# A change to a kernel

A Trainium2 kernel in raw Bass. Each change is traced through the code before it is run; then its result is given, and at the end why.

## The inputs

From the reference program:

~~~python
D_MODEL = 1024
BATCH = 1
SEQ = 512
DEPTH = 1
N_HEADS = 8
N_KV_GROUPS = 2
GROUP_SIZE = N_HEADS // N_KV_GROUPS
HEAD_DIM = 64
NSA_WIDTH = N_HEADS * HEAD_DIM
KV_WIDTH = N_KV_GROUPS * HEAD_DIM
CMP_STRIDE = 16
CMP_BLOCK = 2 * CMP_STRIDE
CMP_HIDDEN = 256
SEL_BLOCK = 64
SEL_PER_CMP = SEL_BLOCK // CMP_STRIDE
N_SELECT = 16
WINDOW = 512
Q_BLOCK = 128
LRU_WIDTH = 512
LRU_BLOCKS = 8
LRU_BLOCK_DIM = LRU_WIDTH // LRU_BLOCKS
CONV_WIDTH = 4
LRU_C = 8.0
N_BUCKETS = 32
MAX_DISTANCE = 128
N_BRANCHES = 2
EPS = 1e-6
NEG = -1e30
FORCE_SCORE = 1e9
IN_SIZES = (NSA_WIDTH, 6 * KV_WIDTH, NSA_WIDTH, 3 * N_HEADS, LRU_WIDTH, LRU_WIDTH, N_BRANCHES * D_MODEL)
D_IN = NSA_WIDTH + 6 * KV_WIDTH + NSA_WIDTH + 3 * N_HEADS + LRU_WIDTH + LRU_WIDTH + N_BRANCHES * D_MODEL
M_HEADS = 4
M_HEAD_DIM = 128
M_WIDTH = M_HEADS * M_HEAD_DIM
CHUNK = 64
D_HEADS = 4
D_HEAD_DIM = 64
D_V_DIM = 2 * D_HEAD_DIM
D_WIDTH = D_HEADS * D_V_DIM
ROPE_THETA = 500000.0
ROPE_DIM = D_HEAD_DIM // 4
def setup_inputs(seed=0):
    out = dict(first_inputs(seed))
    for name, value in second_inputs(seed + 1).items():
        if name != "x":
            out[name + "_2"] = value
    return out
def setup_inputs(seed=0):
    import zlib
    import numpy as np
    out = dict(_drawn_inputs(seed))
    spreads = {}
    factors = {'q_norm_gain': 7.312,
     'k_norm_gain': 5.484,
     'cmp_b1': 7.085,
     'lru_ba': 8.0,
     'lru_bx': 8.0,
     'norm1_w_2': 6.824,
     'b_igate_2': 64.0,
     'conv_b_2': 57.942,
     'mlstm_norm_w_2': 5.03,
     'q_norm_w_2': 8.0,
     'k_norm_w_2': 8.0,
     'lam_q1_2': 64.0,
     'lam_k1_2': 64.0,
     'lam_q2_2': 8.0,
     'lam_k2_2': 8.0,
     'subln_w_2': 4.897,
     'norm2_w_2': 2.866,
     'b_rg_2': 6.79,
     'b_re_2': 5.318}
    for name, (base, spread) in spreads.items():
        noise = np.random.default_rng([zlib.crc32(name.encode()), seed]).standard_normal(out[name].shape)
        drawn = base * np.exp(spread * noise) if base else spread * noise
        out[name] = __import__('jax').numpy.asarray(drawn.astype(out[name].dtype))
    for name, factor in factors.items():
        out[name] = (out[name] * factor).astype(out[name].dtype)
    return out
~~~

## The kernel

This version passes the check below. Parts that the changes do not touch are left out, as marked.

~~~python
import numpy as np
import concourse.bass as bass
from concourse import mybir
F32 = mybir.dt.float32
I32 = mybir.dt.int32
U32 = mybir.dt.uint32
ALU = mybir.AluOpType
ACT = mybir.ActivationFunctionType
AX = mybir.AxisListType
S, D = 512, 1024
NT = 4
NEG = -1e30
# ... lines 13 to 19 left out
def constants():
# ... lines 21 to 23 left out
    parts["ident"] = (p == f)
# ... lines 25 to 60 left out
    def __init__(self, sem, step=1):
        self.sem, self.step, self.n, self.values = sem, step, 0, {}
    def up(self, *name):
        self.n += self.step
        self.values[name] = self.n
        return self.sem, self.step
    def at(self, *name):
        return self.sem, self.values.get(name, 0)
# ... lines 69 to 91 left out
    def wait_ge(self, sem, value):
        if self.seen.get(str(sem), 0) < value:
            self.e.wait_ge(sem, value)
            self.seen[str(sem)] = value
# ... lines 96 to 110 left out
def build(nc, A, out, CD, COFF, CSMALL):
    counts = []
    def sig(*names, step=1):
        made = [Count(nc.alloc_semaphore(n), step) for n in names]
        counts.extend(made)
        return made if len(made) > 1 else made[0]
    def sbuf(name, n):
        return nc.alloc_sbuf_tensor(name, [128, n], F32).ap()
    K = sbuf("K", CSMALL)
# ... lines 120 to 127 left out
    AN = sbuf("AN", AR)
# ... lines 129 to 137 left out
    def k(name):
        o, n = COFF[name]
        return K[:, o:o + n]
    xs = X.rearrange("p (i d) -> p i d", i=NT)
    hT = HT.rearrange("p (c t) -> p c t", c=8)
    ident, ones = k("ident"), k("ones")
# ... lines 144 to 215 left out
    MISC = AN[:, 21984:22552]
# ... lines 217 to 224 left out
    LM, LINE = AN[:, 18944:20992], AN[:, 8704:10752]
    flip, flips = MISC[:, 0:128], MISC[:, 128:256]
# ... lines 227 to 237 left out
    ACC = [MISC[:, 0:256], MISC[:, 256:512]]
# ... lines 239 to 241 left out
    xn2 = AN[:, 0:4096].rearrange("p (i d) -> p i d", i=NT)
    o = 0
    QM = area(2048).rearrange("p (c t) -> p c t", c=4)
    KM = area(2048).rearrange("p (c t) -> p c t", c=4)
    VA = area(4 * 516).rearrange("p (i h d) -> p i h d", i=4, h=4)
    OM = area(2048).rearrange("p (i d) -> p i d", i=4)
    QDR = area(2048).rearrange("p (i d) -> p i d", i=4)
    KDR = area(2048).rearrange("p (i d) -> p i d", i=4)
    VD = area(2048).rearrange("p (i d) -> p i d", i=4)
    QKDo = o
    QDT = area(2048).rearrange("p (c t) -> p c t", c=4)
    KDT = area(2048).rearrange("p (c t) -> p c t", c=4)
    PB2 = [area(512) for _ in range(4)]
    PT2 = [area(512) for _ in range(2)]
    CV = [area(516) for _ in range(2)]
    IG, LF, MR, CUM = (AN[0:4, QKDo + 512 * n:QKDo + 512 * (n + 1)] for n in range(4))
    MT2 = AN[:, QKDo:QKDo + 4096].rearrange("p (i c t) -> p c i t", i=4, c=8)
    TA, TB_ = PB2[0][0:4, :], PB2[1][0:4, :]
    ONE4 = PB2[2][0:4, :]
    EM = ONE4
    RA = [PB2[3], PT2[0], PT2[1], CV[0]]
    CI = CV[1][0:4, 0:512]
    SQ2 = VD.rearrange("p i d -> p (i d)")
    RT = [AN[:, QKDo + 2048 + 256 * n:QKDo + 2048 + 256 * (n + 1)].rearrange("p (i h f) -> p i h f", i=4, h=8)
          for n in range(4)]
    omf = OM.rearrange("p i d -> p (i d)")
    CB = [omf[:, 0:1030], WIQ[:, 3072:4102]]
    HM, HD = QDR, KDR
    kdr = KDR.rearrange("p i d -> p (i d)")
    WB = [kdr[:, 1280:1792], PB2[0]]
    SB = [kdr[:, 0:1280], omf[:, 0:1280]]
    SB2 = [CV[0][:, 0:512], CV[1][:, 0:512]]
    HMT, HDT = QM, KM
    half_t = [hT[:, 4 * a:4 * a + 4, 256 * b:256 * b + 256] for a in range(2) for b in range(2)]
    TS = [X[:, 1024 * n:1024 * n + 1024].rearrange("p (c t) -> p c t", c=4) for n in range(4)]
    WH = [[W[s][:, 1024 * x:1024 * x + 1024].rearrange("p (c f) -> p c f", c=4) for x in range(3)] for s in range(2)]
    WS = [[AN[:, QKDo + 5120 + 1536 * n + 512 * x:QKDo + 5632 + 1536 * n + 512 * x].rearrange("p (c f) -> p c f", c=4)
           for x in range(3)] for n in range(2)]
    WS0 = [[a[:, x, :].rearrange("p (c f) -> p c f", c=4) for x in range(3)] for a in (KM, QM)]
    P1C, U2, U3, U4 = ([SQ2[:, 1024 * n + 256 * x:1024 * n + 256 * x + 256] for n in range(2)] for x in range(4))
    offs = [0, 512, 896, 1152]
    msc = 128.0 ** -0.5
    o = 0
    smn[0] = mark
    XN = area(4096).rearrange("p (i d) -> p i d", i=4)
    XG = [XN[:, i, :] for i in range(4)]
    YO = [area(1024), GBC[:, 0:1024]]
    WR = area(8 * 36).rearrange("p (c n) -> p c n", c=8)
    LG = area(4 * 36).rearrange("p (i n) -> p i n", i=4)
    O1, O2 = (area(128).rearrange("p (i n) -> p i n", i=4) for _ in range(2))
    WRS = area(8 * 36).rearrange("p (c n) -> p c n", c=8)
    RBS = area(36)
    assert o <= 6160
    XGT = [HT[:, 1024 * n:1024 * n + 1024].rearrange("p (c t) -> p c t", c=8) for n in range(2)]
    AG = [HT[:, 2048 + 256 * n:2304 + 256 * n] for n in range(2)]
    AA = [HT[:, 2560 + 256 * n:2816 + 256 * n] for n in range(2)]
    AT = [HT[:, 3072 + 256 * n:3328 + 256 * n].rearrange("p (c t) -> p c t", c=2) for n in range(2)]
    XT3 = [HT[:, 0:2048].rearrange("p (i c t) -> p i c t", i=4, c=4),
           HT[:, 2048:3072].rearrange("p (i c t) -> p i c t", i=2, c=4)]
    R4, EL, TQ, EM2 = (YO[0][:, 32 * n:32 * n + 32] for n in range(4))
    PRE = [YO[0][:, 128 + 32 * n:160 + 32 * n] for n in range(NT)]
    TM = HT[:, 1152:1280].rearrange("p (i n) -> p i n", i=4)
    CH, CW = ([HT[:, a + 128 * n:a + 128 * n + 128].rearrange("p (i n) -> p i n", i=4) for n in range(2)] for a in (3072, 3328))
    RH = HT[:, 3584:4096].rearrange("p (n i r) -> p n i r", n=2, i=4)
    WE = [AN[:, a:a + 4096] for a in (6160, 10256, 18448)] + W[0:3] + [AN[:, 14352:18448], X, W[3]]
    NE = len(WE)
    outr = out.rearrange("a s d -> (a s) d")
    assert mark + 700 < 2700
    RB = small(36)
    LX = small(16).rearrange("p (i n) -> p i n", i=4)
    SS2, BS = small(8), small(4)
    G1, G2, G3, E1, E2, PGT = (small(4) for _ in range(6))
    CNT = small(32)
    RNK = small(8)
    MODP = small(16).rearrange("p (k c) -> p k c", k=2)
    TID, WPL = small(32).bitcast(U32), small(32)
    W0, W1 = small(4), small(4)
    EID, EF, XT, XE, TC, BASE = small(16), small(16), small(32), small(32), small(32), small(32)
    eidi = EID.bitcast(I32)
    FLAG = small(1)
# ... lines 322 to 329 stand in the diff
    x_out = sig("x_half0_out", "x_half1_out", step=16)
    ring = sig(*[f"ring{i}_in" for i in range(4)], step=16)
    last_in = sig("last_chunks0_in", "last_chunks4_in", step=16)
    exp_in = sig(*[f"expert{i}_in" for i in range(NE)], step=16)
    mod_out, mod_back = sig("mod_out", "mod_back", step=16)
    part_in = sig("ada_half0_in", "ada_half1_in", step=16)
    b1_in = sig("b1_in", step=16)
    stage_in = sig(*[f"stage{i}_in" for i in range(4)], step=16)
    xg_in = sig(*[f"xg{i}_in" for i in range(4)], step=16)
    yo_out = sig(*[f"yo{i}_out" for i in range(2)], step=16)
    ones_set, norm_act, norm_dve = sig("ones_set", "norm_act", "norm_dve")
    hn_act, hn_dve, conv_dve, cmp_act, cmp_dve = sig("hn_act", "hn_dve", "conv_dve", "cmp_act", "cmp_dve")
    spl_act, spl_dve, rope_act, rope_dve = sig("spl_act", "spl_dve", "rope_act", "rope_dve")
    lru_act, lru_dve, gate_act = sig("lru_act", "lru_dve", "gate_act")
    sel_act, sel_dve = sig("sel_act", "sel_dve")
    max_dve = sig("max_dve")
    ada_dve, mod_dve = sig("ada_dve", "mod_dve")
    sg_act, mt_dve = sig("sigmoid_act", "mt_dve")
    res_dve, on_act, on_dve = sig("res_dve", "on_act", "on_dve")
    if_act, if_dve = sig("if_act", "if_dve")
    rot_act, rot_dve = sig("rot_act", "rot_dve")
    qk_dve, qk_act, set_dve = sig("qk_dve", "qk_act", "set_dve")
    set_act = sig("set_act")
    mw_dve, mw_act, den_act, den_dve, hm_act = sig("mw_dve", "mw_act", "den_act", "den_dve", "hm_act")
    dmax_dve, dexp_act, diff_dve, hd_act = sig("dmax_dve", "dexp_act", "diff_dve", "hd_act")
    om_act, om_dve = sig("om_act", "om_dve")
    rt_act, rt_dve = sig("rt_act", "rt_dve")
    moe_act, more_dve = sig("moe_act", "more_dve")
# ... lines 358 to 371 stand in the diff
                ("conv_w", A["conv_w"].rearrange("j (r c) -> (j r) c", c=128), 16),
                ("conv_b", r128(A["conv_b"]), 4), ("lru_ba", r128(A["lru_ba"]), 4),
                ("lru_bx", r128(A["lru_bx"]), 4), ("lam", r128(A["lru_lambda"]), 4),
                ("b1", A["cmp_b1"].rearrange("k (r c) -> (k r) c", c=128), 4),
                ("pe", A["cmp_pe"].rearrange("k (j u) d -> (k j) (u d)", u=2), 32)):
            pool.dma_start(ROWA[n:n + cnt, :], src).then_inc(*rows_in.up())
            n += cnt
        for src, cnt in ((A["q_norm_gain"].rearrange("(a d) -> a d", a=1), 1), (A["k_norm_gain"], 3)):
            for half in range(2):
                pool.dma_start(ROWA[n:n + cnt, 64 * half:64 * half + 64], src).then_inc(*rows_in.up())
            n += cnt
        pool.dma_start(ROWA[n:n + 8, :], A["c_2"].rearrange("a (r c) -> (a r) c", c=128)).then_inc(*rows_in.up())
        n = 0
        for src, cnt in (
                (A["norm1_w_2"].rearrange("a (r c) -> (a r) c", c=128), 8),
                (A["norm2_w_2"].rearrange("a (r c) -> (a r) c", c=128), 8),
                (A["conv_w_2"].rearrange("a j (r c) -> (a j r) c", c=128), 32),
                (A["conv_b_2"].rearrange("a (r c) -> (a r) c", c=128), 8),
                (A["subln_w_2"], 1), (A["mlstm_norm_w_2"][0], 4),
                (A["b_ada_2"].rearrange("a (r c) -> (a r) c", c=128), 48)):
            pool.dma_start(ROWB[n:n + cnt, :], src).then_inc(*rows_in.up())
            n += cnt
        for kk in range(2):
            pool.dma_start(w2c[:, kk], A["cmp_w2"][kk].rearrange("(c p) d -> p c d", p=128)).then_inc(*w2c_in.up())
        pool.dma_start(POSI.bitcast(I32), A["positions_2"].rearrange("a (i p) -> p (a i)", p=128),
                       allow_slow_non_contiguous=True).then_inc(*small_in.up())
        for n, nm in enumerate(("q_norm_w_2", "k_norm_w_2")):
            pool.dma_start(QKW[:, 64 * n:64 * n + 64],
                           bass.AP(A[nm].tensor, A[nm].offset, [[0, 128], [1, 64]])).then_inc(*small_in.up())
        for n, nm in enumerate(("lam_q1_2", "lam_k1_2", "lam_q2_2", "lam_k2_2")):
            pool.dma_start(LQ[0:1, 64 * n:64 * n + 64], A[nm]).then_inc(*small_in.up())
        for n, nm in enumerate(("b_igate_2", "b_fgate_2")):
            pool.dma_start(BIF[0:4, n:n + 1], A[nm].rearrange("a h -> h a"),
                           allow_slow_non_contiguous=True).then_inc(*small_in.up())
# ... lines 406 to 412 stand in the diff
                u = B.take(0, 8, "xT", i, q)
                wp.wait_ge(*u.free)
                wp.wait_ge(*norm_dve.at("xn", i))
                for c4 in range(4):
                    t = pe.transpose(u.ap[:, tile(c4)], xn1[:, i, tile(4 * q + c4)], ident)
                t.then_inc(*u.filled)
    def act_norm(act, wa):
        def turned(i):
            u = B.use("xT", i, 1)
            wa.wait_ge(*B.use("gain").out)
            wa.wait_ge(*u.full)
            for c4 in range(4):
                t = act.activation(hT[:, 4 + c4, tile(i)], u.ap[:, tile(c4)], ACT.Identity, scale=NGC[:, 4 + c4:5 + c4])
            t.then_inc(*u.read)
        for i in range(NT):
# ... lines 428 to 437 stand in the diff
    def dve_norm(dve, wd):
        dve.memset(REL[32:33, :], 1.0).then_inc(*ones_set.up())
        u = B.use("gain")
        wd.wait_ge(*u.full)
        dve.tensor_copy(NGC, u.ap[:, 0:8]).then_inc(*u.read)
        def turned(i):
            u = B.use("xT", i, 0)
            wd.wait_ge(*B.use("gain").out)
            wd.wait_ge(*u.full)
            dve.tensor_tensor(hT[:, 0:4, tile(i)], u.ap.rearrange("p (c t) -> p c t", c=4), fv(NGC[:, 0:1], [[1, 4], [0, 128]]),
                              ALU.mult).then_inc(*u.read)
        for i in range(NT):
            wd.wait_ge(*norm_act.at("root", i))
            dve.reciprocal(RS[:, i:i + 1], RS[:, i:i + 1]).then_inc(*norm_dve.up("rs", i))
            wd.wait_ge(*norm_dve.at("rs", i))
            dve.tensor_scalar(xn1[:, i, :], xs[:, i, :], RS[:, i:i + 1], None, ALU.mult).then_inc(*norm_dve.up("xn", i))
            if i:
                turned(i - 1)
        turned(3)
    def wait_hT(w, i):
        w.wait_ge(*B.use("xT", i, 0).out)
        w.wait_ge(*B.use("xT", i, 1).out)
    def pe_line(pe, wp):
        for j in range(4):
            u = B.take(0, 8, "line", j)
# ... lines 463 to 469 stand in the diff
            u = B.use("line", j)
            wd.wait_ge(*u.full)
            dve.tensor_copy(LINE[0:8, j * 512:(j + 1) * 512], u.ap[0:8, :]).then_inc(*u.read)
    def pool_line(pool, wg):
        for j in range(4):
            wg.wait_ge(*B.use("line", j).out)
        pool.dma_start(scr.rearrange("h a n -> h (a n)"), LINE[0:8, :]).then_inc(*line_out.up())
        wg.wait_ge(*line_out.at())
        pool.dma_start(REV.rearrange("p (h k) -> p h k", h=8),
                       bass.AP(scr.tensor, 1024 + 256, [[1, 128], [2048, 8], [1, 256]])).then_inc(*line_back.up())
        for r in range(4):
            pool.dma_start(BCT[31 * r:31 * r + 31],
                           bass.AP(scr.tensor, 2048 * r, [[16, 31], [4 * 2048, 2], [1, 512]])).then_inc(*line_back.up())
    def pe_bias(pe, wp):
        for j in range(4):
            u = B.take(0, 8, "b2", j)
            wp.wait_ge(*u.free)
            wp.wait_ge(*line_back.at())
            pe.matmul(u.ap, flip, REV[:, j * 512:(j + 1) * 512], start=True, stop=True).then_inc(*u.filled)
        for i in range(NT):
            u = B.take(0, 8, "bc", i)
            wp.wait_ge(*u.free)
            for g in range(2):
                t = pe.matmul(u.ap[:, g * 124:(g + 1) * 124], BCT[0:124, g, tile(i)], flips[0:124, 0:124], start=True, stop=True)
            t.then_inc(*u.filled)
    def pe_cols(pe, wp):
        u = B.take(0, 8, "cols")
        wp.wait_ge(*u.free)
        wp.wait_ge(*rows_in.at())
# ... lines 499 to 505 stand in the diff
            act.activation(B2[:, 2 * j:2 * j + 2, :].rearrange("p h k -> p (h k)"), u.ap, ACT.Copy, scale=-1.0).then_inc(*u.read)
        for i in range(NT):
            u = B.use("bc", i)
# ... lines 509 to 515 stand in the diff
        dve.tensor_copy(COLB[:, 0:nB], u.ap[:, 128:128 + nB]).then_inc(*u.read)
    def sp_kvq(sp, ws):
        sp.dma_start(wv(0, 8, 512), wsrc(w1in, 512, 512)).then_inc(*ring[0].up("kv"))
        sp.dma_start(wv(3, 8, 280)[:, :, 0:256], wsrc(w1in, 1024, 256)).then_inc(*ring[3].up("kw"))
        sp.dma_start(wv(3, 8, 280)[:, :, 256:280], wsrc(w1in, 1792, 24)).then_inc(*ring[3].up("kw"))
        sp.dma_start(wv(1, 8, 512), wsrc(w1in, 0, 512)).then_inc(*ring[1].up("q"))
        sp.dma_start(wv(2, 8, 512), wsrc(w1in, 1816, 512)).then_inc(*ring[2].up("u"))
    def pe_tokens(pe, wp, name, slot, nw, tiles=range(NT)):
        for i in tiles:
            u = B.take(0, 8, name, i)
            wp.wait_ge(*u.free)
            wp.wait_ge(*ring[slot].at(name))
            wait_hT(wp, i)
            for c in range(8):
                t = pe.matmul(u.ap[:, 0:nw], hT[:, c, tile(i)], wv(slot, 8, nw)[:, c, :], start=c == 0, stop=c == 7)
            t.then_inc(*u.filled)
    def act_kv(act, wa):
        for i in range(NT):
            u = B.use("kv", i)
            wa.wait_ge(*u.full)
            act.activation(KVD[:, i], fv(u.ap, [[64, 4], [0, 2], [1, 64]]), ACT.Copy)
            wa.wait_ge(*B.use("xT", 3, 0).out)
            act.activation(KV[:, i, 0:256], u.ap[:, 256:512], ACT.Copy).then_inc(*u.read)
    def act_q(act, wa):
        for i in range(NT):
            u = B.use("q", i)
            wa.wait_ge(*u.full)
            wa.wait_ge(*B.use("bc", 3).full)
            act.activation(QR[:, i, :].rearrange("p (r g d) -> p g r d", r=4, g=2),
                           u.ap.rearrange("p (g r d) -> p g r d", g=2, r=4), ACT.Copy).then_inc(*u.read)
    def act_kw(act, wa, tiles):
        for i in tiles:
            u = B.use("kw", i)
            wa.wait_ge(*u.full)
            act.activation(KV[:, i, 256:512], u.ap[:, 0:256], ACT.Copy)
            act.activation(SG[:, i, :], u.ap[:, 256:280], ACT.Copy).then_inc(*u.read)
    def act_headnorm(act, wa):
        wa.wait_ge(*B.use("q", 3).out)
        wa.wait_ge(*line_back.at())
        act.activation(SQ, QR.rearrange("p i d -> p (i d)"), ACT.Square).then_inc(*hn_act.up("q"))
        wa.wait_ge(*B.use("kw", 3).out)
        wa.wait_ge(*B.use("cols").out)
        for j, o0 in enumerate((0, 256)):
            act.activation(GBC[:, 512 * j:512 * j + 512].rearrange("p (i d) -> p i d", i=4), KV[:, :, o0:o0 + 128],
                           ACT.Square).then_inc(*hn_act.up("k", j))
        wa.wait_ge(*hn_dve.at("sum", 1))
        act.activation(HR, HS, ACT.Sqrt, bias=eps, scale=1.0 / 64).then_inc(*hn_act.up("root"))
    def dve_headnorm(dve, wd):
        wd.wait_ge(*hn_act.at("q"))
        dve.tensor_reduce(HS[:, 0:32], SQ.rearrange("p (n d) -> p n d", d=64), AX.X, ALU.add)
        for j in range(2):
            wd.wait_ge(*hn_act.at("k", j))
            dve.tensor_reduce(HS[:, 32 + 8 * j:40 + 8 * j], GBC[:, 512 * j:512 * j + 512].rearrange("p (n d) -> p n d", d=64),
                              AX.X, ALU.add).then_inc(*hn_dve.up("sum", j))
        wd.wait_ge(*hn_act.at("root"))
        dve.reciprocal(HR, HR).then_inc(*hn_dve.up("r"))
        wd.wait_ge(*hn_dve.at("r"))
        qv = QR.rearrange("p i (h d) -> p (i h) d", d=64)
        dve.tensor_tensor(qv, qv, fv(HR[:, 0:32], [[1, 32], [0, 64]]), ALU.mult).then_inc(*hn_dve.up("q"))
        for j, o0 in enumerate((0, 256)):
            v = KV[:, :, o0:o0 + 128].rearrange("p i (g d) -> p i g d", g=2)
            for g in range(2):
                rv = fv(HR[:, 32 + 8 * j + g:33 + 8 * j + g], [[2, 4], [0, 64]])
                dve.tensor_tensor(v[:, :, g, :], v[:, :, g, :], rv, ALU.mult).then_inc(*hn_dve.up("k", j, g))
        dve.tensor_scalar(QG, ca["qg"], -0.125, None, ALU.mult).then_inc(*hn_dve.up("qg"))
    def pool_bd(pool, wg):
        wg.wait_ge(*conv_dve.at("bd0"))
        for n, wn in enumerate(("lru_wa", "lru_wx")):
            v = A[wn].rearrange("(m q) d e -> q d m e", q=2)
            for q in range(2):
                pool.dma_start(BD[64 * q:64 * q + 64, n, :, 64 * q:64 * q + 64], v[q]).then_inc(*bd_in.up())
    def pe_u(pe, wp, ms):
        for m in ms:
            u = B.take(0, 8, "u", m)
            wp.wait_ge(*u.free)
            wp.wait_ge(*ring[2].at("u"))
            for c in range(8):
                t = pe.matmul(u.ap, wv(2, 8, 512)[:, c, tile(m)], hT[:, c, :], start=c == 0, stop=c == 7)
            t.then_inc(*u.filled)
    def act_u(act, wa, ms):
# ... lines 596 to 619 left out
    def pe_blocks(pe, wp):
        for kk in range(2):
            for g in range(2):
# ... lines 623 to 625 left out
                for i in range(NT):
                    t = pe.transpose(u.ap[:, tile(i)], KVD[:, i, 2 * kk + g].rearrange("p u d -> p (u d)"), ident)
                t.then_inc(*u.filled)
    def pe_turns(pe, wp):
        for r in range(4):
# ... lines 631 to 633 left out
            for i in range(NT):
                t = pe.transpose(u.ap[:, tile(i)], QR[:, i, tile(r)], ident)
            t.then_inc(*u.filled)
        for j, o0 in enumerate((0, 256)):
# ... lines 638 to 640 left out
            for i in range(NT):
                t = pe.transpose(u.ap[:, tile(i)], KV[:, i, o0:o0 + 128], ident)
# ... lines 643 to 690 left out
    def pe_turn_hidden(pe, wp):
# ... lines 692 to 694 left out
        for hc in range(2):
            t = pe.transpose(u.ap[:, tile(hc)], HIDT[:, tile(hc)], ident)
        t.then_inc(*u.filled)
    def pe_cmp(pe, wp):
        for kk in range(2):
            u = B.take(0, 8, "cmp", kk)
            wp.wait_ge(*u.free)
            wp.wait_ge(*w2c_in.at())
# ... lines 703 to 734 left out
    def pe_gates(pe, wp):
# ... lines 736 to 738 left out
        pe.transpose(u.ap[:, 0:31], KCN[0:31, :], ident[0:31, 0:31]).then_inc(*u.filled)
        for m in range(4):
            for n in range(2):
# ... lines 742 to 744 left out
                wp.wait_ge(*bd_in.at())
# ... lines 746 to 774 left out
    def dve_scalars(dve, wd):
# ... lines 776 to 794 left out
        wd.wait_ge(*small_in.at())
# ... lines 796 to 844 left out
    def pe_compressed(pe, wp, i, x):
# ... lines 846 to 857 left out
        elif 2 < ph < 5:
# ... lines 859 to 861 left out
            for h4 in range(4):
                t = pe.transpose(u.ap[0:31, tile(h4)], scv[:, 4 * (ph - 3) + h4, :], ident)
# ... lines 864 to 884 left out
    def pe_ada(pe, wp, p):
# ... lines 886 to 890 left out
        if kind in (2, 5):
            p0 = 32 * (kind // 3)
            wp.wait_ge(*bars_in.at())
# ... lines 894 to 901 left out
    def pe_attention(pe, wp):
        for step in range(STEPS):
# ... lines 904 to 924 left out
            if 0 <= step - 4 < NU:
# ... lines 926 to 929 left out
                for j in range(i + 1):
                    t = pe.transpose(u.ap[:, tile(j)], PU[(step - 4) % 5][:, tile(j)], ident)
# ... lines 932 to 940 left out
    av_pe, sc_dve, sc_pool = sig("values_pe", "scale_dve", "scale_pool")
# ... lines 942 to 1050 left out
        for step in range(STEPS):
# ... lines 1052 to 1077 left out
        for step in range(NU + 2):
# ... lines 1079 to 1127 left out
        for step in range(STEPS):
# ... lines 1129 to 1211 left out
        for step in range(3, 32):
# ... lines 1213 to 1244 left out
    def act_merge1(act, wa):
        for n, kind in enumerate((2, 5)):
            wa.wait_ge(*B.use("pT", NU - 1).full)
            wa.wait_ge(*av_pe.at(28))
            act.dma_start(BAR[32 * n:32 * n + 1, :], A["b_ada_2"][:, kind * 1024:(kind + 1) * 1024]).then_inc(*bars_in.up())
        for step in range(32):
# ... lines 1251 to 1264 left out
        for step in range(32):
# ... lines 1266 to 1300 left out
    def pe_turn_x(pe, wp, name, xn, i):
        for q in range(2):
# ... lines 1303 to 1305 left out
            for c4 in range(4):
                t = pe.transpose(u.ap[:, tile(c4)], xn[:, i, tile(4 * q + c4)], ident)
# ... lines 1308 to 1386 left out
    win2_pool, win2_dve = sig("halves_pool", "halves_dve")
# ... lines 1388 to 1490 left out
    def pe_tokens2(pe, wp, name, slot, i, lo=0, hi=8):
# ... lines 1492 to 1518 left out
    def pe_block2(pe, wp):
# ... lines 1520 to 1523 left out
        for n, name in enumerate(("i", "f")):
# ... lines 1525 to 1527 left out
            for i in range(NT):
                t = pe.transpose(u.ap[0:4, tile(i)], IFT[:, i, 4 * n:4 * n + 4], ident)
# ... lines 1530 to 1539 left out
        for j in range(4):
            pe.transpose(u.ap[:, 4 * j:4 * j + 4], CI[:, tile(j)], ident[0:4, 0:4])
            t = pe.transpose(u.ap[:, 16 + 4 * j:20 + 4 * j], EM[:, tile(j)], ident[0:4, 0:4])
        t.then_inc(*u.filled)
        for n, src in enumerate((QDR, KDR)):
            for h in range(4):
# ... lines 1546 to 1548 left out
                for i in range(NT):
                    t = pe.transpose(u.ap[:, tile(i)], src[:, i, tile(h)], ident)
# ... lines 1551 to 1555 left out
    def act_block2(act, wa):
# ... lines 1557 to 1564 left out
        wa.wait_ge(*small_in.at())
# ... lines 1566 to 1697 left out
    def pe_mlstm(pe, wp):
        for h in range(5):
            if h < 4:
                for j in range(4):
# ... lines 1702 to 1704 left out
                    pe.matmul(u.ap[:, 0:n], fv(ident[0:4, h:h + 1], [[0, 128]]), RA[j][0:4, 128 * j:512],
# ... lines 1706 to 1788 left out
    def pe_turn_h(pe, wp, name, src, i, ready):
# ... lines 1790 to 1792 left out
        for c in range(4):
            t = pe.transpose(u.ap[:, tile(c)], src[:, i, tile(c)], ident)
# ... lines 1795 to 1826 left out
    dav_pe = sig("dvalues_pe")
# ... lines 1828 to 1831 left out
    def pe_diff(pe, wp):
        for step in range(ND + 3):
# ... lines 1834 to 1845 left out
            if 0 <= step - 2 < ND:
# ... lines 1847 to 1850 left out
                for j in range(i + 1):
                    t = pe.transpose(u.ap[:, tile(j)], PB2[(step - 2) % 4][:, tile(j)], ident)
# ... lines 1853 to 1863 left out
        for step in range(ND + 3):
# ... lines 1865 to 1907 left out
        for step in range(ND + 3):
# ... lines 1909 to 1967 left out
    win_act, win_dve, win_pool = sig("win_act", "win_dve", "win_pool")
# ... lines 1969 to 2135 left out
    def act_wr(act, wa):
        wa.wait_ge(*B.use("mv", 3, 3).full)
        wa.wait_ge(*hd_act.at(3, 3))
        act.dma_start(WR[:, :, 0:4], A["w_rg_2"][0].rearrange("(c p) n -> p c n", p=128)).then_inc(*wr_in.up())
        act.dma_start(WR[:, :, 4:36], A["w_re_2"][0].rearrange("(c p) n -> p c n", p=128)).then_inc(*wr_in.up())
        act.dma_start(RB[:, 0:4], bass.AP(A["b_rg_2"].tensor, A["b_rg_2"].offset, [[0, 128], [1, 4]])).then_inc(*wr_in.up())
        act.dma_start(RB[:, 4:36], bass.AP(A["b_re_2"].tensor, A["b_re_2"].offset, [[0, 128], [1, 32]])).then_inc(*wr_in.up())
    def pe_router_bias(pe, wp):
        u = B.take(6, 7, "lgb")
        wp.wait_ge(*u.free)
        wp.wait_ge(*wr_in.at())
# ... lines 2147 to 2150 left out
    def dve_router_bias(dve, wd):
        wd.wait_ge(*wr_in.at())
# ... lines 2153 to 2166 left out
    def pe_turn_x3(pe, wp, i, q):
# ... lines 2168 to 2170 left out
        for c4 in range(4):
            t = pe.transpose(u.ap[:, tile(c4)], xs[:, i, tile(4 * q + c4)], ident)
# ... lines 2173 to 2183 left out
    pre_pool = sig("pre_pool")
# ... lines 2185 to 2391 left out
    more_pe = sig("more_pe")
# ... lines 2393 to 2432 left out
    def sp_expert(sp, ws, m, halves=(0, 1)):
# ... lines 2434 to 2514 left out
    def pe_turn_in(pe, wp, e):
        for q in range(2):
# ... lines 2517 to 2519 left out
            for c4 in range(4):
                t = pe.transpose(u.ap[:, tile(c4)], fv(XG[e % 4][:, 4 * q + c4:4 * q + c4 + 1], [[8, 128]]), ident)
            t.then_inc(*u.filled)
    def pe_turn_act(pe, wp, e):
# ... lines 2524 to 2526 left out
        for c in range(2):
            t = pe.transpose(u.ap[:, tile(c)], fv(AA[e % 2][:, c:c + 1], [[2, 128]]), ident)
# ... lines 2529 to 2730 left out
        wp = Waits(pe)
# ... lines 2732 to 2765 left out
        wa = Waits(act)
# ... lines 2767 to 2799 left out
        wd = Waits(dve)
# ... lines 2801 to 2847 left out
def program(nc, shapes):
# ... lines 2849 to 2853 left out
    CD = nc.dram_tensor("in_constants", table.shape, F32, kind="ExternalInput").ap()
    out = nc.dram_tensor("out_0", (1, S, D), F32, kind="ExternalOutput").ap()
    build(nc, A, out, CD, off, n)
# ... lines 2857 to 2869 left out
~~~

## The check

Each version is built for the chip and then run in the instruction-level simulator with its race detector on. The run must end, and the outputs must be finite and agree with the reference within bounds. A version can fail by a data race, a semaphore race, a deadlock, NaN or inf, wrong values, a read of memory that it has not written, or a refusal by the build. The simulator fills memory that was never written with NaN and refuses most reads of bytes that still belong to an earlier tile.

## Change 1, to the kernel above

~~~diff
--- before.py
+++ after.py
@@ -322,8 +322,8 @@
     flagi = small(1).bitcast(I32)
     COL, ROW, WHOLE, NONE_ = (small(8) for _ in range(4))
     x_in = sig(*[f"x{i}_in" for i in range(NT)], step=16)
-    consts_in, gain_in, line_in, rows_in, w2c_in, small_in, bd_in, bars_in, wr_in = sig(
-        "consts_in", "gain_in", "line_in", "rows_in", "w2c_in", "small_in", "bd_in", "bars_in", "wr_in", step=16)
+    consts_in, gain_in, line_in, rows_in, w2c_in, small_in, bd_in, bars_in, wr_in, more_in = sig(
+        "consts_in", "gain_in", "line_in", "rows_in", "w2c_in", "small_in", "bd_in", "bars_in", "wr_in", "more_constants_in", step=16)
     line_out, line_back, xn_out = sig("line_out", "line_back", "xn_out", step=16)
     x_spilled = sig(*[f"x{i}_spilled" for i in range(NT)], step=16)
     x_back = sig(*[f"x{i}_back" for i in range(NT)], step=16)
@@ -358,14 +358,13 @@
     def sp_x(sp, ws):
         for i in range(NT):
             sp.dma_start(xs[:, i, :], A["x"][0, tile(i), :]).then_inc(*x_in[i].up())
+        sp.dma_start(LM[0:33, :], CD[0:33, CSMALL:CSMALL + 2048]).then_inc(*line_in.up())
+        sp.dma_start(MISC[:, 0:256], CD[:, CSMALL + 2048:CSMALL + 2304]).then_inc(*line_in.up())
+        sp.dma_start(K[:, 129:CSMALL], CD[:, 129:CSMALL]).then_inc(*more_in.up())
     def act_loads(act, wa):
-        act.dma_start(K[:, 0:129], CD[:, 0:129]).then_inc(*consts_in.up("ident"))
+        act.dma_start(K[:, 0:129], CD[:, 0:129]).then_inc(*consts_in.up())
         act.dma_start(NG[0:8, :], r128(A["norm_gain"])).then_inc(*gain_in.up())
         act.dma_start(REL[0:32, :], A["rel_bias"]).then_inc(*line_in.up())
-    def act_more_loads(act, wa):
-        act.dma_start(LM[0:33, :], CD[0:33, CSMALL:CSMALL + 2048]).then_inc(*line_in.up())
-        act.dma_start(MISC[:, 0:256], CD[:, CSMALL + 2048:CSMALL + 2304]).then_inc(*line_in.up())
-        act.dma_start(K[:, 129:CSMALL], CD[:, 129:CSMALL]).then_inc(*consts_in.up())
     def pool_loads(pool, wg):
         n = 0
         for name, src, cnt in (
@@ -406,7 +405,7 @@
     def pe_norm(pe, wp):
         u = B.take(0, 8, "gain")
         wp.wait_ge(*gain_in.at())
-        wp.wait_ge(*consts_in.at("ident"))
+        wp.wait_ge(*consts_in.at())
         pe.transpose(u.ap[:, 0:8], NG[0:8, :], ident[0:8, 0:8]).then_inc(*u.filled)
         for i in range(NT):
             for q in range(2):
@@ -428,10 +427,8 @@
             wa.wait_ge(*x_in[i].at())
             act.activation(xn1[:, i, :], xs[:, i, :], ACT.Square, accum_out=SS[:, i:i + 1]).then_inc(*norm_act.up("sum", i))
             wa.wait_ge(*norm_act.at("sum", i))
-            wa.wait_ge(*consts_in.at("ident"))
+            wa.wait_ge(*consts_in.at())
             act.activation(RS[:, i:i + 1], SS[:, i:i + 1], ACT.Sqrt, bias=eps, scale=1.0 / D).then_inc(*norm_act.up("root", i))
-            if i == 1:
-                act_more_loads(act, wa)
             if i:
                 turned(i - 1)
         turned(3)
@@ -463,7 +460,7 @@
             wp.wait_ge(*u.free)
             wp.wait_ge(*line_in.at())
             wp.wait_ge(*ones_set.at())
-            wp.wait_ge(*consts_in.at())
+            wp.wait_ge(*more_in.at())
             pe.matmul(u.ap[0:8, :], REL[0:33, :], LM[0:33, j * 512:(j + 1) * 512], start=True, stop=True).then_inc(*u.filled)
     def dve_line(dve, wd):
         for j in range(4):
@@ -499,7 +496,7 @@
         pe.transpose(u.ap[:, 0:nA], ROWA[0:nA, :], ident[0:nA, 0:nA])
         pe.transpose(u.ap[:, 128:128 + nB], ROWB[0:nB, :], ident[0:nB, 0:nB]).then_inc(*u.filled)
     def act_bias(act, wa):
-        wa.wait_ge(*consts_in.at())
+        wa.wait_ge(*more_in.at())
         for j in range(4):
             u = B.use("b2", j)
             wa.wait_ge(*u.full)
@@ -509,7 +506,7 @@
             wa.wait_ge(*u.full)
             act.activation(BC[:, i].rearrange("p h c -> p (h c)"), u.ap[:, 0:248], ACT.Copy).then_inc(*u.read)
     def dve_cols(dve, wd):
-        wd.wait_ge(*consts_in.at())
+        wd.wait_ge(*more_in.at())
         u = B.use("cols")
         wd.wait_ge(*u.full)
         dve.tensor_copy(COLA[:, 0:nA], u.ap[:, 0:nA])
~~~

### Trace

1. The diff, hunk by hunk.
- Names: one more step-16 semaphore, `more_in` ("more_constants_in"). Ten targets, ten strings.
- `sp_x`: after four `xs` loads, SP also issues LM[0:33] (`line_in`), MISC[:, 0:256] (`line_in`) and K[:, 129:CSMALL] (`more_in`).
- `act_loads`: K[:, 0:129] now increments `consts_in` without a name. `act_more_loads` is deleted.
- `pe_norm`: `consts_in.at("ident")` becomes `consts_in.at()`.
- `act_norm`: the same rename, and the call at `i == 1` is removed.
- `pe_line`, `act_bias`, `dve_cols`: `consts_in.at()` becomes `more_in.at()`.

2. Semaphore values of the constants. Before, `consts_in` went to 16 ("ident") and then to 32 (unnamed). Now one DMA raises it, so `at()` is 16. `more_in` also has one DMA and `at()` is 16. The Trainium skill's DMA page says only the full 16 means the data has landed, and that two DMAs in flight on one semaphore can meet an intermediate threshold between them. Does a wait at 16 still face a second DMA? None remains on `consts_in` in the printed code, and `more_in` has only the K load. Both waits are unambiguous.

3. Is an old name still read? `at("ident")` would return `values.get(name, 0)`, a wait for 0. The printed uses were in `pe_norm` and `act_norm`, and both now say `at()`. Nothing printed still asks for "ident". A forgotten `at()` that meant the whole table would now cover only columns 0 to 128. The printed whole-table waits are `pe_line`, `act_bias` and `dve_cols`, all three converted.

4. Columns needed early. `pe_norm` reads `ident[0:8, 0:8]` and then the full `ident` after `consts_in.at()`. The ACT square root reads `eps`. The old code waited only for the K[:, 0:129] load before the same reads, and that load is unchanged in extent: 128 identity columns plus one. These reads sit under the same 16 increments of the same DMA as before. The K[:, 129:] load writes disjoint columns.

5. Value of `line_in`. Writers: REL on ACT (+16), LM on SP (+16), MISC on SP (+16), total 48. Before, the three were all on ACT, total 48. `pe_line` executes `wp.wait_ge(*line_in.at())`. With the total 48, every one of the three DMAs must have posted all its increments, whichever queue issued it and in whatever order they completed. Completion order across queues is not used.

6. Does `at()` give 48 in the emitted code? `up` does `self.n += self.step; self.values[name] = self.n`, and `at` reads the latest stored value. PE waits on ACT's, DVE's and Pool's counts, so values must be known before some blocks are emitted. If a second pass reset `n` and overwrote `values` while emitting SP before PE and PE before ACT, `line_in.at()` could read 32 in PE, leaving REL uncovered. Formerly a single engine raised this count, so that partial value could not appear at a block emitted before ACT. The replay and the order of the blocks stand in left-out lines (about 2700 to 2869). This remains the one place the page cannot settle; no printed line shows a partial read.

7. First reads of LM, REL and MISC. `pe_line` for j = 0 reads REL[0:33] and LM[0:33, 0:512] after `line_in` 48, `ones_set` (row 32 of REL) and `more_in` 16. For j = 3 it reads columns 1536 to 2047 of LM. `flip` and `flips` are MISC[:, 0:256], read by `pe_bias` on the same PE queue after `pe_line`, so the wait at 48 precedes them. `act_bias` writes B2 and BC from PSUM after `u.full`.

8. LM and MISC now land at the very start. Could they hit bytes in use by the norm? LM is AN columns 18944 to 20991; MISC's first 256 are 21984 to 22239. The place of `xn1` is left out. Formerly ACT issued these DMAs after `root 1`, before `turned(0)`, with no wait for PE's transposes of `xn1[:, 0]` and none for DVE's `tensor_scalar` into `xn1[:, 1]`; ACT's own Squares of tiles 2 and 3 also followed without waiting for them. An overlap with any tile of `xn1` would have been an unordered access under that placement too. The same reasoning covers hT, whose `turned` writes came after the issue. What ran before the issue on ACT was only the Squares of tiles 0 and 1, SS, RS, and the loads of K, NG and REL. SS, RS, NG and REL are still used after the old issue point: the reciprocal of RS, REL in `pe_line`. NG is read by PE unordered with that issue. So the earlier time meets no earlier user that the old time excluded.

9. Waits lost with the removed call. The issue used to follow `x_in[0..1]`, `norm_act` sum 0 and 1, and `consts_in` 16. The last protected the shared `consts_in` counter; its separate counter now does that job. The x waits protected nothing these DMAs write. The destinations are first written by these DMAs at the kernel's start, so there is no prior reader to wait for among the printed lines.

10. Neighbours on the queues. SP issues without waits: four x loads, three new loads, then the ring loads in `sp_kvq`. SP depends on nothing here, so no cycle can form. ACT loses three issues; `act_bias` waits for `more_in`, raised by SP unconditionally. DVE in `dve_cols` likewise. No deadlock.

11. Legality. SP plain copies are F32 to F32 from DRAM to SBUF, with no cast. Partition dimensions are 33, 128 and 128 with contiguous rows; 33 rows give few descriptors, far below 65,535. One more semaphore is allocated; the total cannot be formed from the printed lines, but growth is one.

12. Later readers of `ones` and other K columns relied on PE, ACT or DVE having passed the full-table wait. Each of those three still passes a wait for the same DMA at the same point. Pool's printed code reads no K columns.

13. Weighing. No certain fault appears. The riskiest access is PE's read of REL and LM in `pe_line`, with `line_in` now raised from two queues; `wp.wait_ge(*line_in.at())` at 48 closes it, provided the unseen replay gives the total. Were that value 32, the result would be a wait that different increments can meet. The forecast is a pass.

Verdict before the run: it passes the check (chance of passing: 80 in 100).

### Result

The version passed the check.

## Why change 1 passed

A near version failed with a semaphore race:

~~~text
SemaphoreRace: Activation (I-4291) waits for semaphore $120 consts_in >= 16, which can be met by Activation (I-4284) (incremented it to 16) and also by SP (I-9476) (incremented it to 32): on hardware the wait may pass after either.
~~~

From that version to this one:

~~~diff
--- before.py
+++ after.py
@@ -323,6 +323,6 @@
     COL, ROW, WHOLE, NONE_ = (small(8) for _ in range(4))
     x_in = sig(*[f"x{i}_in" for i in range(NT)], step=16)
-    consts_in, gain_in, line_in, rows_in, w2c_in, small_in, bd_in, bars_in, wr_in = sig(
-        "consts_in", "gain_in", "line_in", "rows_in", "w2c_in", "small_in", "bd_in", "bars_in", "wr_in", step=16)
+    consts_in, gain_in, line_in, rows_in, w2c_in, small_in, bd_in, bars_in, wr_in, more_in = sig(
+        "consts_in", "gain_in", "line_in", "rows_in", "w2c_in", "small_in", "bd_in", "bars_in", "wr_in", "more_constants_in", step=16)
     line_out, line_back, xn_out = sig("line_out", "line_back", "xn_out", step=16)
     x_spilled = sig(*[f"x{i}_spilled" for i in range(NT)], step=16)
@@ -361,7 +361,7 @@
         sp.dma_start(LM[0:33, :], CD[0:33, CSMALL:CSMALL + 2048]).then_inc(*line_in.up())
         sp.dma_start(MISC[:, 0:256], CD[:, CSMALL + 2048:CSMALL + 2304]).then_inc(*line_in.up())
-        sp.dma_start(K[:, 129:CSMALL], CD[:, 129:CSMALL]).then_inc(*consts_in.up())
+        sp.dma_start(K[:, 129:CSMALL], CD[:, 129:CSMALL]).then_inc(*more_in.up())
     def act_loads(act, wa):
-        act.dma_start(K[:, 0:129], CD[:, 0:129]).then_inc(*consts_in.up("ident"))
+        act.dma_start(K[:, 0:129], CD[:, 0:129]).then_inc(*consts_in.up())
         act.dma_start(NG[0:8, :], r128(A["norm_gain"])).then_inc(*gain_in.up())
         act.dma_start(REL[0:32, :], A["rel_bias"]).then_inc(*line_in.up())
@@ -406,5 +406,5 @@
         u = B.take(0, 8, "gain")
         wp.wait_ge(*gain_in.at())
-        wp.wait_ge(*consts_in.at("ident"))
+        wp.wait_ge(*consts_in.at())
         pe.transpose(u.ap[:, 0:8], NG[0:8, :], ident[0:8, 0:8]).then_inc(*u.filled)
         for i in range(NT):
@@ -428,5 +428,5 @@
             act.activation(xn1[:, i, :], xs[:, i, :], ACT.Square, accum_out=SS[:, i:i + 1]).then_inc(*norm_act.up("sum", i))
             wa.wait_ge(*norm_act.at("sum", i))
-            wa.wait_ge(*consts_in.at("ident"))
+            wa.wait_ge(*consts_in.at())
             act.activation(RS[:, i:i + 1], SS[:, i:i + 1], ACT.Sqrt, bias=eps, scale=1.0 / D).then_inc(*norm_act.up("root", i))
             if i:
@@ -461,5 +461,5 @@
             wp.wait_ge(*line_in.at())
             wp.wait_ge(*ones_set.at())
-            wp.wait_ge(*consts_in.at())
+            wp.wait_ge(*more_in.at())
             pe.matmul(u.ap[0:8, :], REL[0:33, :], LM[0:33, j * 512:(j + 1) * 512], start=True, stop=True).then_inc(*u.filled)
     def dve_line(dve, wd):
@@ -497,5 +497,5 @@
         pe.transpose(u.ap[:, 128:128 + nB], ROWB[0:nB, :], ident[0:nB, 0:nB]).then_inc(*u.filled)
     def act_bias(act, wa):
-        wa.wait_ge(*consts_in.at())
+        wa.wait_ge(*more_in.at())
         for j in range(4):
             u = B.use("b2", j)
@@ -507,5 +507,5 @@
             act.activation(BC[:, i].rearrange("p h c -> p (h c)"), u.ap[:, 0:248], ACT.Copy).then_inc(*u.read)
     def dve_cols(dve, wd):
-        wd.wait_ge(*consts_in.at())
+        wd.wait_ge(*more_in.at())
         u = B.use("cols")
         wd.wait_ge(*u.full)
~~~

The place that could most easily break is the early load of the second part of K. It moved from ACT to SP, where nothing orders it against the identity load. In the kernel before, ACT issued it in `act_more_loads` only after its own `wa.wait_ge(*consts_in.at("ident"))`, and that order kept the value 16 unambiguous.

The near version let SP raise the same count. Its message says that the wait for `consts_in >= 16` by Activation (I-4291) could be met by Activation (I-4284), making 16, and also by SP (I-9476), making 32. The waiting instruction is likely the one before the Sqrt in `act_norm`. SP's increments could have filled the 16 while the identity and `eps` columns were still in flight. The Trainium skill's DMA page describes this for two DMAs in flight on one semaphore.

Here SP's load ends in `.then_inc(*more_in.up())`, so each of the two semaphores has one DMA and a wait at its full 16. `line_in` is shared by ACT and SP, but `pe_line` waits for the total, 3 × 16 = 48, which no subset can reach. The rule comes from the message and from that page.

On a chip. No chip run of this version is shown, and a pass in the simulator leaves that open.

The trace in hindsight. The forecast was right. Steps 2 and 9 decided it: one DMA per semaphore, and the ACT wait that the moved load used to follow had guarded, for that load, only the shared count. Step 5 correctly closes `line_in` at 48.

Step 12 is incomplete in "still passes a wait for the same DMA": the old wait at 32 covered both K loads, while `more_in` at 16 covers only columns from 129. PE and ACT also wait for `consts_in` 16; DVE gets that order through the "gain" fill, which PE makes after its wait.

Step 6 rested on left-out lines; the pass settles that no partial `line_in` value harmed this build. Step 8 argued around the unseen place of `xn1`; the pass settles that in the simulator.

To carry over. When a DMA moves to another queue, list the waits that preceded it and check every intermediate value of its semaphore: if another DMA there is no longer ordered with it, a wait that counts one of the two and not the other is unsound; restore the order with a wait before the later DMA is issued, count both, or use a separate semaphore. When one wait is split in two, check that each reader still has both loads ordered before it.
